# A change to a kernel

A Trainium2 kernel in Tile. Each change is traced through the code before it is run; then its result is given, and at the end why.

## The inputs

From the reference program:

~~~python
D_MODEL = 1024
BATCH = 1
SEQ = 512
DEPTH = 2
RW_HEADS = 8
RW_HEAD_DIM = 64
RW_WIDTH = RW_HEADS * RW_HEAD_DIM
RW_DECAY_RANK = 64
RW_ICLR_RANK = 64
RW_GATE_RANK = 128
RW_COLS = 3 * RW_WIDTH + RW_DECAY_RANK + RW_ICLR_RANK + RW_GATE_RANK
RW_GN_EPS = 64e-5
RET_HEADS = 4
RET_QK_DIM = 64
RET_V_DIM = 128
RET_QK_WIDTH = RET_HEADS * RET_QK_DIM
RET_V_WIDTH = RET_HEADS * RET_V_DIM
RET_COLS = 2 * RET_QK_WIDTH + 2 * RET_V_WIDTH
RET_CHUNK = 128
ROPE_BASE = 10000.0
SG_GROUPS = 4
SG_CHUNK = 128
SG_WIDTH = 512
SG_GROUP_DIM = SG_WIDTH // SG_GROUPS
SG_COLS = 2 * SG_WIDTH
N_BRANCH = 3
BRANCH_WIDTH = 512
GATE_COLS = N_BRANCH * D_MODEL
IN_COLS = RW_COLS + RET_COLS + SG_COLS + GATE_COLS
D_FF = 2816
CONV_WIDTH = 3
EPS = 1e-6
kernel_name = "hybrid_rwkv7_retention_sgu_gated_merge"
~~~

The reference program's inputs, by name, type and shape:

~~~text
x: float32 [1, 512, 1024]
norm1_g: float32 [2, 1024]
w_in: float32 [2, 1024, 7424]
rw_mu: float32 [2, 1792]
rw_w0: float32 [2, 512]
rw_w_up: float32 [2, 64, 512]
rw_a0: float32 [2, 512]
rw_a_up: float32 [2, 64, 512]
rw_g_up: float32 [2, 128, 512]
rw_k_k: float32 [2, 512]
rw_k_a: float32 [2, 512]
rw_r_k: float32 [2, 8, 64]
rw_lnx_g: float32 [2, 8, 64]
rw_lnx_b: float32 [2, 8, 64]
sg_ln_g: float32 [2, 512]
sg_ln_b: float32 [2, 512]
sg_w_s: float32 [2, 4, 128, 128]
sg_b: float32 [2, 4, 128]
w_branch: float32 [2, 3, 512, 1024]
w_out: float32 [2, 1024, 1024]
norm2_g: float32 [2, 1024]
ffn_w_up: float32 [2, 1024, 5632]
ffn_conv_w: float32 [2, 3, 5632]
ffn_conv_b: float32 [2, 5632]
ffn_w_down: float32 [2, 2816, 1024]
final_g: float32 [1024]
~~~

## The kernel

This version passes the check below. Parts that the changes do not touch are left out, as marked.

~~~python
import math
from contextlib import ExitStack, nullcontext, suppress
import numpy as np
import concourse.bass as bass
from concourse import mybir
F32 = mybir.dt.float32
F32R = mybir.dt.float32r
AF = mybir.ActivationFunctionType
ALU = mybir.AluOpType
AX = mybir.AxisListType
ADD, SUB, MUL, POW, MAX = ALU.add, ALU.subtract, ALU.mult, ALU.pow, ALU.max
L = 2
D = 1024
S = 512
NC = 4
NFF = 22
DFF = 2816
RWC, RETC, SGC = 1792, 1536, 1024
NU, NR, NFP = 31, 16, 39
FILL = (35, 2, 1)
SEQ = "0 H 0 S 0 U S U S 0 S 0 0 S 2 2 Y 0 0 2 1 2 1 2 1 2 1 2 1 2 1 1 1"
NRAW = 3
AHEAD = {None: 2, "p": 4, "r": 3, "f": 3, "u": 5}
EXP_HALF = math.exp(-0.5)
PC = {}
_o = 0
for _n, _w in (("n1", 8), ("mu", 14), ("kk", 4), ("ka", 4), ("a0", 4), ("w0", 4), ("rk", 4), ("lg", 4), ("lb", 4),
               ("n2", 8), ("cw0", 44), ("cw1", 44), ("cw2", 44), ("cb", 44), ("fg", 8), ("sg", 4), ("sb", 4)):
    PC[_n] = _o
    _o += _w
NPC = _o
CC = {}
_o = 0
for _n, _w in (("ident", 128), ("le", 128), ("bones", 128), ("ones", 1), ("bones2", 2), ("rmask", 512), ("kdec", 4), ("rdec", 2), ("mhalf", 32), ("ehalf", 1), ("eps", 1)):
    CC[_n] = _o
    _o += _w
NCC = _o
class Emit:
    def __init__(self, ctx, tc, a, plan=None):
        self.plan, self.used = plan, []
        self.raws, self.parts, self.nraw, self.npart = [], [], 0, 0
        self.pool, self.fp, self.pin, self.keep, self.turn = None, None, False, False, 4
        self.tc, self.nc, self.a = tc, tc.nc, a
        tp = lambda n, b, **k: ctx.enter_context(tc.tile_pool(name=n, bufs=b, **k))
        self.cp = tp("cp", 1)
        self.wp = tp("wp", 2)
        self.up = tp("up", NU)
        self.rg = tp("rg", NR)
        self.sp = tp("sp", 2)
        self.pa = tp("pa", 4, space=bass.MemoryType.PSUM)
        self.ps = tp("ps", 4, space=bass.MemoryType.PSUM)
        self.dp = tp("dp", 1, space=bass.MemoryType.DRAM)
        self.cnt = 0
    def nm(self, s):
        self.cnt += 1
        return f"{s}_{self.cnt}"
    def u(self, shape=(128, 512), dt=F32, n="u"):
        return self.up.tile(list(shape), dt, name=self.nm(n), tag="u")
    def acc(self, shape=(128, 512)):
        return self.pa.tile(list(shape), F32, name=self.nm("acc"), tag="acc")
    def sm(self, shape=(128, 512)):
        return self.ps.tile(list(shape), F32, name=self.nm("sm"), tag="sm")
    def small(self, shape, n="s", bufs=None):
        kw = {} if bufs is None else {"bufs": bufs}
        return self.sp.tile(list(shape), F32, name=self.nm(n), tag=n, **kw)
    def rw(self, shape, n, bufs):
        return self.rwp.tile(list(shape), F32, name=self.nm(n), tag=n, bufs=bufs)
    def r(self, shape=(128, 512), dt=F32, n="r"):
        return self.rg.tile(list(shape), dt, name=self.nm(n), tag="r")
    def unit(self, name, l, i, c0, n=512):
        at = len(self.used)
        self.used.append((name, l, i, c0, n, self.pool))
        if self.plan is None:
            self.load(self.used[at])
            self.part(self.used[at])
            return self.parts.pop()
        assert self.plan[at] == self.used[at]
        done = 0
        while self.npart < len(self.plan):
            u = self.plan[self.npart]
            if u[5] == "p" and done > 1 and self.npart > at:
                break
            done += 1
            if self.npart > at and (self.npart - at > AHEAD[u[5]] or u[5] == "f" and self.fp is None):
                break
            while self.nraw < min(self.npart + NRAW, len(self.plan)):
                self.load(self.plan[self.nraw])
            self.part(u)
        return self.parts.pop(0)
    def kept(self, i):
        if self.keep:
            self.tc.keep_in_program_order(i)
    def load(self, u):
        name, l, i, c0, n, _ = u
        raw = self.wp.tile([128, 512], F32, name=self.nm("wr"), tag="wr", bufs=NRAW)
        with self.tc.high_priority():
            self.kept(self.nc.sync.dma_start(raw[:, :n], self.a[name][l, i][:, c0:c0 + n]))
        self.raws.append(raw)
        self.nraw += 1
    def part(self, u):
        raw, n, pool = self.raws.pop(0), u[4], u[5]
        self.turn = (self.turn + 1) % 5 if pool == "p" else 4
        if pool is None or self.turn < 3:
            hi, lo = [self.wp.tile([128, 512], F32R, name=self.nm(t), tag=t, bufs=3) for t in ("wh", "wl")]
        else:
            hi, lo = [{"f": self.f, "r": self.r, "u": self.u, "p": self.u}[pool](dt=F32R, n=t) for t in ("sh", "sl")]
        with self.tc.high_priority() if pool in (None, "p") else nullcontext():
            self.kept(self.nc.scalar.copy(hi[:, :n], raw[:, :n]))
            self.kept(self.nc.vector.tensor_tensor(lo[:, :n], raw[:, :n], hi[:, :n], op=SUB))
        self.parts.append((hi, lo))
        self.npart += 1
    def split(self, src, al=None):
        al = al or self.u
        hi, lo = al(dt=F32R, n="hi"), al(dt=F32R, n="lo")
        self.nc.scalar.copy(hi, src)
        self.nc.vector.tensor_tensor(lo, src, hi, op=SUB)
        return hi, lo
    def mm3(self, ps, w, x, start, stop):
        (wh, wl), (xh, xl) = w, x
        def mm(*x, **y):
            i = self.nc.tensor.matmul(*x, **y)
            if self.pin:
                self.tc.keep_in_program_order(i)
        mm(ps, wh, xl, start=start, stop=False)
        mm(ps, wh, xh, start=False, stop=False)
        mm(ps, wl, xh, start=False, stop=stop)
    def matF(self, ps, w, xs):
        for _ in self.matFg(ps, w, xs):
            pass
    def matFg(self, ps, w, xs):
        K = len(xs)
        for k0 in range(0, K, 4):
            nk = min(4, K - k0)
            hi, lo = self.unit(*w[:3], w[3] + k0 * 128, nk * 128)
            for j in range(nk):
                k = k0 + j
                sl = slice(j * 128, j * 128 + 128)
                self.mm3(ps, (hi[:, sl], lo[:, sl]), xs[k], k == 0, k == K - 1)
            yield
    def colF(self, l, idx):
        ps = self.acc()
        self.matF(ps, ("wall", l, idx, 0), self.h)
        return ps
    def supK(self, l, idx):
        pss = [self.acc() for _ in range(NC)]
        for k in range(8):
            w = self.unit("wall", l, idx + k // 2, k % 2 * 512)
            xh, xl = self.h[k]
            for c in range(NC):
                cs = slice(c * 128, c * 128 + 128)
                self.mm3(pss[c], (xh[:, cs], xl[:, cs]), w, k == 0, k == 7)
            if k < 7:
                yield
        return pss
    def supT(self, l, idx):
        w = [self.unit("wall", l, idx + k // 2, k % 2 * 512) for k in range(8)]
        for c in range(NC):
            ps = self.acc()
            for k in range(8):
                (wh, wl), (xh, xl) = w[k], self.h[k]
                xh, xl = xh[:, c * 128:c * 128 + 128], xl[:, c * 128:c * 128 + 128]
                self.mm3(ps, (xh, xl), (wh, wl), k == 0, k == 7)
            yield c, ps
    def norm_z(self, st, xj, gname):
        g = self.p(gname, len(st["z"]))
        hi, lo = self.u(dt=F32R, n="hi"), self.u(dt=F32R, n="lo")
        self.kept(self.nc.scalar.activation(hi, xj, AF.Copy, scale=g))
        self.kept(self.nc.vector.scalar_tensor_tensor(lo, xj, g, hi, op0=MUL, op1=SUB))
        st["z"].append((hi, lo))
    def norm_sq(self, st, xj):
        sq = self.u(n="sq")
        self.kept(self.nc.scalar.activation(sq, xj, AF.Square))
        if st["acc"] is not None:
            self.kept(self.nc.vector.tensor_tensor(sq, st["acc"], sq, op=ADD))
        st["acc"] = sq
    def norm_new(self):
        return {"z": [], "acc": None}
    def norm_stats(self, st):
        nc = self.nc
        pt = self.sm((128, 4))
        for c in range(NC):
            self.tc.keep_in_program_order(nc.tensor.matmul(pt[:, c:c + 1], st["acc"][:, c * 128:c * 128 + 128], self.c("ones")[:, 0:1], start=True, stop=True))
        ms = self.small((128, 4), "ms")
        nc.vector.tensor_scalar(ms, pt, 1.0 / D, 1e-6, op0=MUL, op1=ADD)
        self.rsT = self.small((128, 4), "rs")
        nc.gpsimd.tensor_tensor(self.rsT, ms, self.c("mhalf")[:, 0:4], op=POW)
    def norm_rows(self):
        pb = self.sm()
        for c in range(NC):
            self.tc.keep_in_program_order(self.nc.tensor.transpose(pb[:, c * 128:c * 128 + 128], self.rsT[:, c:c + 1].to_broadcast([128, 128]), self.c("ident")))
        self.rsF = self.small((128, 512), "rsF", bufs=1)
        self.nc.scalar.copy(self.rsF, pb)
    def firstF(self, l, ids, st, at):
        self.h = st["z"]
        pss = [self.acc() for _ in ids]
# ... lines 196 to 205 left out
    def c(self, n):
        i = list(CC).index(n)
        end = list(CC.values())[i + 1] if i + 1 < len(CC) else NCC
        return self.con[:, CC[n]:end]
    def p(self, n, j):
        return self.pc[:, PC[n] + j:PC[n] + j + 1]
    def run(self):
        nc, tc, a, V = self.nc, self.tc, self.a, self.nc.vector
        self.con = self.cp.tile([128, NCC], F32, name="con")
        self.rst = self.cp.tile([128, 512], F32, name="rst")
        self.bonesR = self.cp.tile([128, 128], F32R, name="bonesR")
        self.ones = self.cp.tile([128, 128], F32R, name="ones")
        V.memset(self.rst, 1.0)
        wu = self.acc()
        for i in range(5):
            nc.tensor.matmul(wu[:, 0:256], self.rst[:, 0:128], self.rst[:, 256:512], start=True, stop=True)
        self.pc = self.sp.tile([128, 64], F32, name="g1", tag="g1", bufs=1)
        st = self.norm_new()
        xs = [self.u(n="x") for _ in range(8)]
        self.keep = True
        with tc.high_priority():
            tc.keep_in_program_order(nc.scalar.dma_start(self.pc[:, 0:8], a["pcols"][0][:, PC["n1"]:PC["n1"] + 8]))
            for j in range(8):
                tc.keep_in_program_order((nc.scalar if j in (1, 3) else nc.sync).dma_start(xs[j], a["xT"][:, j, :]))
                if self.plan and j in (0, 2, 3):
                    self.load(self.plan[self.nraw])
        tc.keep_in_program_order(nc.scalar.copy(self.small((128, 1), "ms"), self.rst[:, 0:1]))
        tc.keep_in_program_order(nc.scalar.copy(self.ones, self.rst[:, 0:128]))
        for step in "z0 w z1 z2 z3 w w z4 z5 w z6 z7 w s0 s1 s2 w s3 s4 s5 s6 s7".split():
            if step == "w":
                if self.plan:
                    if self.nraw == self.npart:
                        self.load(self.plan[self.nraw])
                    self.part(self.plan[self.npart])
            elif step[0] == "z":
                self.norm_z(st, xs[int(step[1])], "n1")
            else:
                self.norm_sq(st, xs[int(step[1])])
        self.keep = False
        self.load_pc(0)
        tc.keep_in_program_order(nc.scalar.dma_start(self.con, a["con"]))
        xd = [a["xT"][:, j, :] for j in range(8)]
        for l in range(L):
# ... lines 249 to 258 left out
    def load_pc(self, l):
        self.pc = self.sp.tile([128, NPC], F32, name=self.nm("pc"), tag="pc")
        self.tc.keep_in_program_order(self.nc.scalar.dma_start(self.pc, self.a["pcols"][l]))
    def mixer(self, l, nst):
        self.pool = None
        with self.tc.tile_pool(name=f"rw{l}", bufs=1) as rp:
# ... lines 265 to 267 left out
        for _ in self.filler:
            pass
        self.rp = self.tc.tile_pool(name=f"ff{l}", bufs=NFP)
        self.fp = self.rp.__enter__()
        self.gup, self.bs, self.ws = self.f(n="gup"), self.f((128, 4, 128), n="bs"), self.f((128, 4, 128), n="ws")
        with self.tc.high_priority():
            self.nc.sync.dma_start(self.gup, self.a["gup"][l])
        self.nc.sync.dma_start(self.bs.rearrange("p g i -> p (g i)"), self.a["sgb"][l:l + 1, :].to_broadcast([128, 512]))
        self.nc.sync.dma_start(self.ws, self.a["sgw"][l])
        self.pool = "f"
        sg, out = self.sgu_v(l), self.rwkv_out(l, *st)
        self.nc.vector.tensor_tensor(self.ws, self.ws, self.c("le").unsqueeze(1).to_broadcast([128, 4, 128]), op=MUL)
        self.wsp = self.split(self.ws.rearrange("p g i -> p (g i)"), self.f)
        for step in (sg, sg, out, sg, None, out, sg, out, out):
            next(step) if step else self.sgu_bias()
        yrw, ysg, mg, out, m2 = self.yrw, [], [], [], 0
        self.pool = "r"
        rest = self.sgu_u(l, range(2, 4))
        rows = iter([(None, 0, (0, 1)), (0, 1), (1, 2, (2,)), (2, 3, (3,)), (3, None)])
        for step in SEQ.split():
            if step == "S":
                ysg += self.ret_row(*next(rows))
            elif step == "H":
                self.ret_heads()
            elif step == "U":
                next(rest), next(rest)
            elif step == "Y":
                yret = self.ret_out()
            elif step == "0":
                mg.append(self.merge(l, 0, len(mg), yrw))
            elif step == "2":
                mg[m2] = self.merge(l, 2, m2, ysg, mg[m2])
                m2 += 1
            else:
                out.append(self.split(self.merge(l, 1, len(out), yret, mg[len(out)], self.nc.vector), self.f))
        return out
    def fillers(self, l):
        yield from self.gates(l)
        yield from self.ret_proj(l)
        self.ug = []
        yield from self.sgu_u(l, range(2))
    def gates(self, l):
        self.gd = {}
        for br in range(3):
            for m in range(8):
# ... lines 313 to 317 left out
                t = self.u(n="gth")
                self.nc.vector.tensor_tensor(t, pg, self.rsF, op=MUL)
                self.nc.scalar.activation(t, t, AF.Tanh, scale=0.5)
                d = self.dp.tile([128, 512], F32, name=self.nm("gd"))
                self.nc.scalar.dma_start(d, t)
                self.gd[br, m] = d
                yield
    def fill(self, n, pin=False):
        self.pin = pin
        for _ in range(n):
            next(self.filler, None)
        self.pin = False
    def f(self, shape=(128, 512), dt=F32, n="a"):
        return self.fp.tile(list(shape), dt, name=self.nm(n), tag="a")
    def rwkv(self, l, nst):
        nc, V, A, a = self.nc, self.nc.vector, self.nc.scalar, self.a
        T, P = nc.tensor, nc.gpsimd
        q8 = lambda t: t.rearrange("p (c t) -> p c t", t=64)
        pcol = lambda n, w: self.pc[:, PC[n]:PC[n] + w]
        omu = self.small((128, 14), "omu", bufs=1)
        po = self.tc.keep_in_program_order if l == 0 else lambda i: i
        po(V.tensor_scalar(omu, pcol("mu", 14), -1.0, 1.0, op0=MUL, op1=ADD))
        haw = self.small((128, 8), "haw")
        V.tensor_scalar(haw, pcol("a0", 8), 0.5, None, op0=MUL)
        hka = self.small((128, 4), "hka")
        V.tensor_scalar(hka, pcol("ka", 4), 0.5, None, op0=MUL)
        oka = self.small((128, 4), "oka")
        V.tensor_scalar(oka, pcol("ka", 4), -0.5, 1.0, op0=MUL, op1=ADD)
        nkk = self.small((128, 4), "nkk")
        V.tensor_scalar(nkk, pcol("kk", 4), -0.5, None, op0=MUL)
        n2, nw = self.small((128, 32), "n2"), self.small((128, 4, 4, 2), "nw")
        Ws = []
        for i in range(2):
            wua, s = self.u(n="wua"), self.u(dt=F32R, n="wus")
            self.tc.keep_in_program_order(nc.scalar.dma_start(wua, a["wua"][l, i]))
            A.copy(s, wua)
            Ws.append((wua, s))
        ids, at = ((12, 4, 0), (3, 4)) if l else ((12, 4, 0, 8), (6, 7))
        ready = dict(zip(ids, self.firstF(l, ids, nst, at)))
        for i, (wua, s) in enumerate(Ws):
            self.tc.keep_in_program_order(P.tensor_tensor(s[64:128, :], wua[64:128, :], s[64:128, :], op=SUB))
            Ws[i] = s
        def col(m):
            ps = ready.pop(m) if m in ready else self.colF(l, m)
            p = self.r(n="rwp")
            V.tensor_tensor(p, ps, self.rsF, op=MUL)
            t = self.r(n="rwc")
            A.activation(t, p, AF.Identity, scale=omu[:, m:m + 1])
            V.scalar_tensor_tensor(t[:, 1:], p[:, :511], self.p("mu", m), t[:, 1:], op0=MUL, op1=ADD)
            return t
# ... lines 368 to 381 left out
        GB = self.rwp.tile([128, 32, 128], F32, name=self.nm("GB"))
        F = self.rwp.tile([128, 4, 8], F32, name=self.nm("F"))
        xb, U, St = [self.rwp.tile([128, 4, 64], F32, name=self.nm(n)) for n in ("XB", "U", "S")]
        hv, po = [slice(0, 64), slice(64, 128)], self.tc.keep_in_program_order
        X, Y, BK, Vf, bv = [], [], [], [], []
        kc, rc = [], []
        def cols3(m):
            kc.append(col(4 + m))
            rc.append(col(m))
            Vf.append(col(8 + m))
# ... lines 392 to 447 left out
        def bonus(m):
            kp, r, v = kc[m], rc[m], Vf[m]
            V.scalar_tensor_tensor(kp, r, self.p("rk", m), kp, op0=MUL, op1=MUL)
            kh, kl = self.split(kp, self.r)
            pbn = self.sm()
            T.matmul(pbn, self.bonesR, kl, start=True, stop=False)
            T.matmul(pbn, self.bonesR, kh, start=False, stop=True)
            V.tensor_tensor(kp, v, pbn, op=MUL)
            bv.append(kp)
# ... lines 457 to 476 left out
        V.tensor_scalar(gd, gd, 0.5, 0.5, op0=MUL, op1=ADD)
# ... lines 478 to 482 left out
        Vt, yT, mh = [None] * 8, [], [(m, h) for m in range(4) for h in range(2)]
        def mm(o, l, r, start=False):
            po(T.matmul(o, l, r, start=start, stop=True, skip_group_check=True))
        def vpair(c):
            pv = self.sm((128, 4, 128))
            for m in range(4):
                po(T.transpose(pv[:, m, :], Vf[m][:, c * 64:c * 64 + 128], self.c("ident")))
            wp = self.rw((128, 2, 4, 64), "cs", 3)
            for i in range(2):
                Vt[c + i] = wp[:, i]
                for h in range(2):
                    A.copy(wp[hv[1 - h], i], pv[hv[i], :, 64 * h:64 * h + 64])
# ... lines 495 to 497 left out
        Q = self.sm((128, 2, 4, 64))
        for m, h in mh:
            mm(Q[hv[h], 1, m, :], Y[m][hv[1 - h], 0, 0:64], Vt[0][hv[1 - h], m, :], m == 0)
        for c in range(8):
# ... lines 502 to 524 left out
            Q = self.sm((128, 2, 4, 64)) if c < 7 else None
# ... lines 526 to 566 left out
            nc.gpsimd.tensor_tensor(rs, s2, self.c("mhalf")[:, 0:8], op=POW)
# ... lines 568 to 570 left out
    def rwkv_out(self, l, yT, bv, gd):
        nc, V, A, T, a = self.nc, self.nc.vector, self.nc.scalar, self.nc.tensor, self.a
        gw, gx = self.split(self.gup, self.f), self.split(gd, self.f)
        self.yrw = []
        for m in range(4):
            ms = slice(m * 128, m * 128 + 128)
            pt = self.sm()
            for c in range(NC):
                self.tc.keep_in_program_order(T.transpose(pt[:, c * 128:c * 128 + 128], yT[c][:, ms], self.c("ident")))
            t = self.f(n="yF")
            A.activation(t, pt, AF.Identity, scale=self.p("lg", m), bias=self.p("lb", m))
            V.tensor_tensor(t, t, bv[m], op=ADD)
            pg = self.sm()
            self.mm3(pg, (gw[0][:, ms], gw[1][:, ms]), gx, True, True)
            V.tensor_tensor(t, t, pg, op=MUL)
            self.yrw.append(self.split(t, self.f))
            yield
    def solve(self, G, n2):
        V, A, T = self.nc.vector, self.nc.scalar, self.nc.tensor
        flat = lambda t: t.rearrange("p t s -> p (t s)")
        po = self.tc.keep_in_program_order
        grp = [slice(32 * i, 32 * i + 32) for i in range(4)]
        def diag(d):
            for i, R in enumerate(grp):
                g = G[R, :, 32 * (i % 2):32 * (i % 2) + 32]
                o, s = (d[R], g) if d is GD else (g, d[R])
                if i < 2:
                    A.copy(o, s)
                else:
                    self.nc.gpsimd.tensor_copy(o, s)
        GD = self.rw((128, 32, 32), "cs", 3)
# ... lines 602 to 604 left out
        NS = self.rw((128, 32, 32), "cs", 3)
        TS = self.rw((128, 32, 32), "cs", 3)
        TMP = self.rwp.tile([128, 288], F32, name=self.nm("TMP"))
# ... lines 608 to 611 left out
        V.transpose(nu, n2)
        V.tensor_tensor(NS, NS, nu.unsqueeze(1).to_broadcast([128, 32, 32]), op=MUL)
        for k in range(31):
            r, c = 31 - k, k + 1
            tmp = TMP[:, :r * c].rearrange("p (r c) -> p r c", c=c)
            V.tensor_tensor(tmp, NS[:, k + 1:, k:k + 1].to_broadcast([128, r, c]),
                            TS[:, k:k + 1, :c].to_broadcast([128, r, c]), op=MUL)
            V.tensor_tensor(TS[:, k + 1:, :c], TS[:, k + 1:, :c], tmp, op=ADD)
        V.tensor_tensor(TS, TS, nu.unsqueeze(2).to_broadcast([128, 32, 32]), op=MUL)
        TD = self.rw((128, 32, 32), "cs", 3)
        V.transpose(TD.rearrange("p u s -> p s u"), TS.rearrange("p t s -> p s t"))
        TT = self.rw((128, 32, 32), "cs", 3)
        V.transpose(TT.rearrange("p u t -> p t u"), TS)
        diag(TT)
        lo = [slice(64 * h, 64 * h + 32) for h in range(2)]
        hi = [slice(64 * h + 32, 64 * h + 64) for h in range(2)]
        self.fill(FILL[0])
        zs = [self.r((128, 16, 32), n="zs") for _ in range(2)]
        z = [[self.sm((128, 16, 32)) for _ in range(2)] for _ in range(2)]
        for g, i in [(g, i) for g in range(2) for i in range(16)]:
            for h in range(2):
                po(T.matmul(z[g][h][(hi, lo)[i % 2][h], i, :], G[lo[h], 16 * g + i, 32:64], TD[lo[h], 16 * g + i, :], start=True, stop=True))
        for g in range(2):
            for h in range(2):
                for e in range(2):
                    (V.tensor_copy if h else A.copy)(zs[g][hi[h], e::2], z[g][h][(hi, lo)[e][h], e::2])
        self.fill(FILL[1], True)
        pt = [[self.sm((128, 16, 32)) for _ in range(2)] for _ in range(2)]
        for g, i in [(g, i) for g in range(2) for i in range(16)]:
            for h in range(2):
                po(T.matmul(pt[g][h][(lo, hi)[i % 2][h], i, :], zs[g][hi[h], i, :], TT[hi[h], 16 * g + i, :], start=True, stop=True))
        for g in range(2):
            for h in range(2):
                for e in range(2):
                    (V.tensor_copy if h else A.copy)(G[lo[h], 16 * g + e:16 * g + 16:2, 32:64], pt[g][h][(lo, hi)[e][h], e::2])
    def ret_proj(self, l):
        nc, V, A, a = self.nc, self.nc.vector, self.nc.scalar, self.a
        pss = yield from self.supK(l, 14)
        self.ro, self.vt, self.yg, self.R, self.Rc, self.sc = [], [], [], None, None, None
        qs = [self.u(n="qs") for _ in pss]
        for c, ps in enumerate(pss):
            A.activation(qs[c], ps, AF.Identity, scale=self.rsT[:, c:c + 1])
        yield
        rot, pss = self.rotate(l, qs), []
        del qs
        for i, out in ((18, self.vt), (22, self.yg)):
            g = self.supK(l, i)
            while True:
                try:
                    next(g)
                except StopIteration as e:
                    pss = e.value
                    break
                next(rot, None)
                yield
            for c, ps in enumerate(pss):
                t = self.u(n="vt")
                A.activation(t, ps, AF.Identity, scale=self.rsT[:, c:c + 1])
                if i == 22:
                    th = self.u(n="sth")
                    A.activation(th, t, AF.Tanh, scale=0.5)
                    V.scalar_tensor_tensor(t, th, 1.0, t, op0=ADD, op1=MUL)
                out.append(t)
            yield
    def rotate(self, l, qs):
        nc, V, a, po = self.nc, self.nc.vector, self.a, self.tc.keep_in_program_order
        for c in range(NC):
            s = qs.pop(0)
            if c % 2 == 0:
                tab = [self.u((128, 2, 256), n="tab") for _ in range(2)]
# ... lines 682 to 684 left out
            Cc, Ss = [t[:, c % 2, :].rearrange("p (h d) -> p h d", d=32) for t in tab]
            o = self.u(n="ro")
            ov = o.rearrange("p (h e d) -> p h e d", e=2, d=32)
            b = self.u((128, 8, 2, 32), n="rb_")
            po(V.tensor_tensor(ov, src, Cc.unsqueeze(2).to_broadcast([128, 8, 2, 32]), op=MUL))
            po(V.tensor_tensor(b[:, :, 0, :], src[:, :, 1, :], Ss, op=MUL))
            yield
            po(V.tensor_tensor(b[:, :, 1, :], src[:, :, 0, :], Ss, op=MUL))
            po(V.tensor_tensor(ov[:, :, 0, :], ov[:, :, 0, :], b[:, :, 0, :], op=SUB))
            po(V.tensor_tensor(ov[:, :, 1, :], ov[:, :, 1, :], b[:, :, 1, :], op=ADD))
            self.ro.append(o)
            yield
    def ret_heads(self):
        A, V, T, po = self.nc.scalar, self.nc.vector, self.nc.tensor, self.tc.keep_in_program_order
        self.qF, self.kF = [], []
        for j in range(4):
            pt = self.sm((128, 4, 128))
            for c in range(NC):
                po(T.transpose(pt[:, c, :], self.ro[c][:, j * 128:j * 128 + 128], self.c("ident")))
            t = self.r((128, 4, 128), n="qF" if j < 2 else "kF")
            (V.tensor_copy if j % 2 else A.copy)(t, pt)
            (self.qF if j < 2 else self.kF).append(t)
        self.kd = []
        for c in range(NC - 1):
            kd = self.r((128, 4, 64), n="kd")
            V.tensor_tensor(kd, self.ro[c][:, 256:512].rearrange("p (h d) -> p h d", d=64),
                            self.c("kdec").unsqueeze(2).to_broadcast([128, 4, 64]), op=MUL)
            self.kd.append(kd)
    def ret_row(self, read, score, gates=()):
        nc, V, A, T, po = self.nc, self.nc.vector, self.nc.scalar, self.nc.tensor, self.tc.keep_in_program_order
        hv = [slice(0, 64), slice(64, 128)]
        out = [self.sgu_out(g) for g in gates]
        R, X, hd = self.R, [self.sm((128, 4, 128)) for _ in range(2)], [(j, h) for j in range(2) for h in range(2)]
        new = [True, True]
        def mm(h, i, lhsT, rhs, stop=True):
            po(T.matmul(X[h][:, i, :], lhsT, rhs, start=new[h], stop=stop, skip_group_check=True))
            new[h] = False
        if read is not None:
            v, g = self.vt[read], self.yg[read]
            for j, h in hd:
                i = 2 * j + h
                mm(h, j, self.sc[:, j, h, :], v[:, 128 * i:128 * i + 128], read == 0)
            for j, h in hd if read else ():
                mm(h, j, self.qF[j][hv[h], read, :], self.Rc[hv[h], j, :])
        if score is not None:
            for j, h in hd:
                mm(h, 2 + j, self.kF[j][hv[h], score, :], self.qF[j][hv[h], score, :])
        if read is not None:
            y = self.u((128, 2, 2, 128), n="ry")
            for h in range(2):
                A.copy(y[:, :, h, :], X[h][:, 0:2, :])
        if score is not None:
            sc = self.u((128, 2, 2, 128), n="sc")
            rm = self.c("rmask").rearrange("p (j h i) -> p j h i", h=2, i=128)
            for h in range(2):
                V.tensor_tensor(sc[:, :, h, :], X[h][:, 2:4, :], rm[:, :, h, :], op=MUL)
            self.sc, self.Rc = sc, R
            if score < NC - 1:
                kd, v = self.kd.pop(0), self.vt[score]
                pk = self.sm((128, 2, 128))
                for j, h in hd:
                    i = 2 * j + h
                    po(T.matmul(pk[hv[h], j, :], kd[:, i, :], v[:, 128 * i:128 * i + 128], start=j == 0, stop=True, skip_group_check=True))
                Rn = self.small((128, 2, 128), "R")
                for j in range(2):
                    if score == 0:
                        V.tensor_copy(Rn[:, j, :], pk[:, j, :])
                    else:
                        V.scalar_tensor_tensor(Rn[:, j, :], R[:, j, :], self.c("rdec")[:, j:j + 1], pk[:, j, :], op0=MUL, op1=ADD)
                self.R = Rn
        if read is not None:
            y = y.rearrange("p j h e -> p (j h) e")
            sq = self.u((128, 4, 128), n="rsq")
            A.activation(sq, y, AF.Square)
            ss = self.small((128, 4), "rss")
            V.tensor_reduce(ss, sq, axis=AX.X, op=ADD)
            V.tensor_scalar(ss, ss, 4.0 / 128, 4e-6, op0=MUL, op1=ADD)
            rr = self.small((128, 4), "rrr")
            nc.gpsimd.tensor_tensor(rr, ss, self.c("mhalf")[:, 0:4], op=POW)
            for i in range(4):
                o = g[:, 128 * i:128 * i + 128]
                V.scalar_tensor_tensor(o, y[:, i, :], rr[:, i:i + 1], o, op0=MUL, op1=MUL)
        return out
    def ret_out(self):
        out = []
        for h in range(4):
            pt = self.sm()
            for c in range(NC):
                self.tc.keep_in_program_order(self.nc.tensor.transpose(pt[:, c * 128:c * 128 + 128], self.yg[c][:, h * 128:h * 128 + 128], self.c("ident")))
            out.append(self.split(pt, self.f))
        return out
    def sgu_v(self, l):
        nc, V, A, a = self.nc, self.nc.vector, self.nc.scalar, self.a
        self.vg = []
        for c, ps in self.supT(l, 30):
            v = self.r(n="sgv")
            A.activation(v, ps, AF.Gelu, scale=self.rsT[:, c:c + 1])
            st = self.small((128, 6), "bst")
            V.bn_stats(st, v)
            mv = self.small((128, 2), "bmv")
            V.bn_aggr(mv, st)
            ve = self.small((128, 1), "bve")
            V.tensor_scalar(ve, mv[:, 1:2], 1e-6, None, op0=ADD)
            rs = self.small((128, 1), "brs")
            nc.gpsimd.tensor_tensor(rs, ve, self.c("mhalf")[:, 0:1], op=POW)
            V.tensor_scalar(v, v, mv[:, 0:1], rs[:, 0:1], op0=SUB, op1=MUL)
            self.vg.append(v)
            yield
    def sgu_u(self, l, gs):
        for g in gs:
            pu = self.acc()
            f = self.matFg(pu, ("wall", l, 26 + g, 0), self.h)
            next(f)
            yield
            next(f)
            ug = self.u(n="sgu")
            self.nc.vector.tensor_tensor(ug, pu, self.rsF, op=MUL)
            self.nc.scalar.activation(ug, ug, AF.Gelu)
            self.ug.append(ug)
            yield
    def sgu_bias(self):
        nc, V = self.nc, self.nc.vector
        bs = self.bs
        pb = self.sm((128, 4, 128))
        for i in (1, 0):
            nc.tensor.matmul(pb, self.ones, self.wsp[i], start=i == 1, stop=i == 0)
        for g in range(4):
            V.scalar_tensor_tensor(bs[:, g, :], pb[:, g, :], self.p("sb", g), bs[:, g, :], op0=MUL, op1=ADD)
    def sgu_out(self, g):
        V, T = self.nc.vector, self.nc.tensor
        pm = self.sm((128, 4, 128))
        for c in range(NC):
            self.tc.keep_in_program_order(T.matmul(pm[:, c, :], self.vg[c][:, g * 128:g * 128 + 128], self.ws[:, g, :], start=True, stop=True))
        t = self.u((128, 4, 128), n="sgm")
        V.scalar_tensor_tensor(t, pm, self.p("sg", g), self.bs[:, g, :].unsqueeze(1).to_broadcast([128, 4, 128]), op0=MUL, op1=ADD)
        t2 = t.rearrange("p c i -> p (c i)")
        V.tensor_tensor(t2, t2, self.ug[g], op=MUL)
        return self.split(t2, self.f)
    def merge(self, l, br, m, y, sum=None, add=None):
        nc = self.nc
        t = self.f(n="gth")
        nc.gpsimd.dma_start(t, self.gd[br, m])
        ps = self.acc()
        self.matF(ps, ("wall", l, 58 + br * 4 + m // 2, m % 2 * 512), y)
        nc.vector.scalar_tensor_tensor(t, t, 1.0, ps, op0=ADD, op1=MUL)
        if sum is None:
            return t
        (add or nc.gpsimd).tensor_tensor(sum, sum, t, op=ADD)
        return sum
    def wout(self, l, mg, xd, st):
        nc, V = self.nc, self.nc.vector
# ... lines 836 to 846 left out
    def ffn_up(self, l, st):
        nc, V, A = self.nc, self.nc.vector, self.nc.scalar
        nt = [0]
        def at():
            nt[0] += 1
            return (self.f if nt[0] <= NFP else self.r)(dt=F32R, n="ah")
# ... lines 853 to 875 left out
    def ffn_down(self, l, act, x, st):
        nc, V = self.nc, self.nc.vector
# ... lines 878 to 880 left out
        for m in range(8):
# ... lines 882 to 889 left out
            if l < L - 1:
                d = self.dp.tile([128, 512], F32, name=self.nm("xd"))
# ... lines 892 to 894 left out
    def finish(self, l, act, x, acc):
        nc, V, A, T = self.nc, self.nc.vector, self.nc.scalar, self.nc.tensor
        self.pool = "u"
        w = [self.unit("wdn", l, 7, k * 512, min(512, DFF - k * 512)) for k in range(6)]
        po = self.tc.keep_in_program_order
        pt = self.sm((128, 4))
        hs = [slice(0, 256), slice(256, 512)]
        pss, gx = [self.acc((128, 256)) for _ in range(2)], []
        def prod(h, k0, k1):
            for k in range(k0, k1):
                ks = slice(k % 4 * 128, k % 4 * 128 + 128)
                (wh, wl), (xh, xl) = w[k // 4], act[k]
                self.mm3(pss[h], (wh[:, ks], wl[:, ks]), (xh[:, hs[h]], xl[:, hs[h]]), k == 0, k == NFF - 1)
        def square(h):
            sq = self.u((128, 256), n="sq")
            for e in range(2):
                es = slice(128 * e, 128 * e + 128)
                xi = x[7][:, 256 * h + 128 * e:256 * h + 128 * e + 128]
                po(V.scalar_tensor_tensor(xi, pss[h][:, es], 0.5, xi, op0=MUL, op1=ADD))
                po(A.activation(sq[:, es], xi, AF.Square))
            return sq
        def stats(h, sq):
            for e in range(2):
                c = 2 * h + e
                po(T.matmul(pt[:, c:c + 1], sq[:, 128 * e:128 * e + 128], self.c("ones"), start=False, stop=True, skip_group_check=True))
            ms, rs = self.small((128, 2), "ms"), self.small((128, 2), "rs")
            po(A.activation(ms, pt[:, 2 * h:2 * h + 2], AF.Sqrt, scale=1.0 / D, bias=self.c("eps")))
            po(V.reciprocal(rs, ms))
            return rs
        def out(h, rs):
            pb = [self.sm((128, 256)) for _ in range(1 + h)]
            for p in pb:
                for e in range(2):
                    po(T.transpose(p[:, 128 * e:128 * e + 128], rs[:, e:e + 1].to_broadcast([128, 128]), self.c("ident")))
            return pb
        def scale(h, pb):
            if gx:
                pbs = self.u((128, 256), n="pbs")
                po(A.copy(pbs, pb[1]))
            order = (0, 2, 1, 3, 4, 5, 6, 7) if gx else range(8)
            for j in order:
                t = self.u((128, 256), n="o")
                if gx and j < 2:
                    nc.gpsimd.tensor_tensor(t, gx[j], pbs, op=MUL)
                else:
                    po(V.scalar_tensor_tensor(t, x[j][:, hs[h]], self.p("fg", j), pb[0], op0=MUL, op1=MUL))
                (nc.scalar if j in (1, 4, 6) else nc.sync).dma_start(self.a["out"][:, j, hs[h]], t)
        self.pin = True
        prod(0, 0, 8)
        for c in range(NC):
            po(T.matmul(pt[:, c:c + 1], acc[:, 128 * c:128 * c + 128], self.c("ones"), start=c == 0, stop=False, skip_group_check=True))
        prod(0, 8, NFF)
        sq = square(0)
# ... lines 948 to 957 left out
        rs = stats(1, square(1))
        scale(1, out(1, rs))
_INV_FREQ = [float.fromhex(s) for s in (
    "0x1.0000000000000p+0 0x1.7c65c60000000p-1 0x1.1a9f260000000p-1 0x1.a3f4960000000p-2 "
    "0x1.3803020000000p-2 0x1.cfa0800000000p-3 0x1.5875480000000p-3 0x1.ffd7080000000p-4 "
    "0x1.7c47540000000p-4 0x1.1a88860000000p-4 0x1.a3d2fc0000000p-5 0x1.37ea0a0000000p-5 "
    "0x1.cf7b660000000p-6 0x1.5859b60000000p-6 0x1.ffae120000000p-7 0x1.7c28e60000000p-7 "
    "0x1.1a71ec0000000p-7 0x1.a3b1680000000p-8 0x1.37d1120000000p-8 0x1.cf56460000000p-9 "
    "0x1.583e260000000p-9 0x1.ff85260000000p-10 0x1.7c0a780000000p-10 0x1.1a5b4a0000000p-10 "
    "0x1.a38fca0000000p-11 0x1.37b8240000000p-11 0x1.cf31380000000p-12 0x1.5822940000000p-12 "
    "0x1.ff5c2c0000000p-13 0x1.7bec160000000p-13 0x1.1a44b60000000p-13 0x1.a36e2e0000000p-14").split()]
def _constants():
    i = np.arange(128)
    con = {}
    con["ident"] = np.eye(128)
    le = (i[:, None] <= i[None, :]).astype(np.float64)
    con["le"] = le
    con["bones"] = ((i[:, None] // 64) == (i[None, :] // 64)).astype(np.float64)
    con["ones"] = np.ones((128, 1))
    con["bones2"] = ((i[:, None] // 64) == np.arange(2)[None]).astype(np.float64)
    lg = np.log(1.0 - 2.0 ** (-5.0 - np.arange(4))).astype(np.float32).astype(np.float64)
    rm = le[:, None, :] * np.exp(-(i[:, None, None] + 1.0) * lg[None, :, None]) * 0.125
    con["rmask"] = rm.reshape(128, 512)
    con["kdec"] = np.exp((127.0 - i[:, None]) * lg[None]) * 0.125
    con["rdec"] = np.exp(128.0 * lg)[2 * np.arange(2)[None] + i[:, None] // 64]
    con["mhalf"] = np.full((128, 32), -0.5)
    con["eps"] = np.full((128, 1), 1e-6)
    con["ehalf"] = np.full((128, 1), -0.5 * EXP_HALF)
    c = np.concatenate([con[n] for n in CC], 1).astype(np.float32)
    ang = np.arange(S, dtype=np.float32)[:, None] * np.asarray(_INV_FREQ, np.float32)[None]
    cs = np.stack([np.cos(ang.astype(np.float64)), np.sin(ang.astype(np.float64))], 0)
    qd = np.exp((np.arange(S) % 128 + 1.0)[:, None] * lg[None])
    q = cs[:, :, None, :] * qd[None, :, :, None]
    k = np.repeat(cs[:, :, None, :], 4, 2)
    rot = np.stack([q, k], 2).reshape(2, 4, 128, 256).transpose(2, 0, 1, 3)
    return c, np.ascontiguousarray(rot).astype(np.float32)
def _chunks(w):
    K, N = w.shape
    return w.reshape(K // 128, 128, N // 128, 128).transpose(2, 1, 0, 3).reshape(N // 128, 128, K)
def _tblock(w):
    return w.reshape(4, 2, 128, 512).transpose(0, 2, 1, 3).reshape(4, 128, 1024)
def _cols(v):
    return v.reshape(-1, 128).T
def _layout(i):
    wall, wdn, pcols = [], [], []
    for l in range(L):
        w = i["w_in"][l]
        b = RWC + RETC
        gate0 = b + SGC
        parts = [_chunks(w[:, :RWC])]
        for j in range(3):
            parts.append(_tblock(w[:, RWC + 512 * j:RWC + 512 * j + 512]))
        parts.append(_chunks(w[:, b:b + 512]))
        parts.append(_tblock(w[:, b + 512:b + 1024]))
        parts.append(_chunks(w[:, gate0:]))
        for j in range(3):
            parts.append(_chunks(i["w_branch"][l, j]).reshape(4, 2, 128, 512).transpose(0, 2, 1, 3).reshape(4, 128, 1024))
        parts.append(_chunks(i["w_out"][l]))
        parts.append(_chunks(i["ffn_w_up"][l]).reshape(2, NFF, 128, 1024).transpose(1, 0, 2, 3).reshape(2 * NFF, 128, 1024))
        wall.append(np.concatenate(parts, 0))
        wdn.append(_chunks(i["ffn_w_down"][l]))
        c = {"n1": i["norm1_g"][l], "mu": i["rw_mu"][l], "kk": i["rw_k_k"][l], "ka": i["rw_k_a"][l], "a0": i["rw_a0"][l], "w0": i["rw_w0"][l],
             "rk": i["rw_r_k"][l], "lg": i["rw_lnx_g"][l], "lb": i["rw_lnx_b"][l], "n2": i["norm2_g"][l],
             "cw0": i["ffn_conv_w"][l, 0], "cw1": i["ffn_conv_w"][l, 1], "cw2": i["ffn_conv_w"][l, 2],
             "cb": i["ffn_conv_b"][l], "fg": i["final_g"], "sg": i["sg_ln_g"][l], "sb": i["sg_ln_b"][l]}
        pcols.append(np.concatenate([_cols(c[n]) for n in PC], 1))
    con, rot = _constants()
    return {
        "xT": i["x"][0].T.reshape(8, 128, S).transpose(1, 0, 2),
        "con": con, "rot": rot,
        "wall": np.stack(wall), "wdn": np.stack(wdn), "pcols": np.stack(pcols),
        "wua": np.stack([np.concatenate([i[n]] * 2, 1) for n in ("rw_w_up", "rw_a_up")], 1), "gup": i["rw_g_up"],
        "sgb": i["sg_b"].reshape(L, 512),
        "sgw": i["sg_w_s"].transpose(0, 3, 1, 2),
    }
class _Noted(Exception):
    pass
def kernel(**inputs):
    import concourse.bacc as _bacc
    import concourse.tile as _tile
    from concourse.bass_utils import run_bass_kernel_spmd as _run
    arrays = {n: np.ascontiguousarray(v) for n, v in _layout({n: np.asarray(v) for n, v in inputs.items()}).items()}
    plan = None
    for last in (False, True):
        nc = _bacc.Bacc("TRN2", target_bir_lowering=False, num_devices=1)
        args = {n: nc.dram_tensor(n, v.shape, F32, kind="ExternalInput").ap() for n, v in arrays.items()}
        args["out"] = nc.dram_tensor("out", (128, 8, S), F32, kind="ExternalOutput").ap()
# ... lines 1045 to 1051 left out
    y = r.results[0]["out"]
    return np.ascontiguousarray(y.transpose(1, 0, 2).reshape(D, S).T)[None]
~~~

## The check

Each version is built for the chip and then run in the instruction-level simulator with its race detector on. The run must end, and the outputs must be finite and agree with the reference within bounds. A version can fail by a data race, a semaphore race, a deadlock, NaN or inf, wrong values, a read of memory that it has not written, or a refusal by the build. The simulator fills memory that was never written with NaN and refuses most reads of bytes that still belong to an earlier tile. Tile gives a tile its slot at its first write; tiles of one tag take their slots in the order in which the code first writes them, while other ready work may be reordered; a deadlock over slots is found when the kernel is built.

## Change 1, to the kernel above

~~~diff
--- before.py
+++ after.py
@@ -18,7 +18,7 @@
 RWC, RETC, SGC = 1792, 1536, 1024
 NU, NR, NFP = 31, 16, 39
 FILL = (35, 2, 1)
-SEQ = "0 H 0 S 0 U S U S 0 S 0 0 S 2 2 Y 0 0 2 1 2 1 2 1 2 1 2 1 2 1 1 1"
+SEQ = "K 0 H 0 S 0 U S U S 0 S 0 0 S 2 2 Y 0 0 2 1 2 1 2 1 2 1 2 1 2 1 1 1"
 NRAW = 3
 AHEAD = {None: 2, "p": 4, "r": 3, "f": 3, "u": 5}
 EXP_HALF = math.exp(-0.5)
@@ -31,7 +31,7 @@
 NPC = _o
 CC = {}
 _o = 0
-for _n, _w in (("ident", 128), ("le", 128), ("bones", 128), ("ones", 1), ("bones2", 2), ("rmask", 512), ("kdec", 4), ("rdec", 2), ("mhalf", 32), ("ehalf", 1), ("eps", 1)):
+for _n, _w in (("ident", 128), ("le", 128), ("bones", 128), ("ones", 1), ("bones2", 2), ("spare", 6), ("mhalf", 32), ("ehalf", 1), ("eps", 1)):
     CC[_n] = _o
     _o += _w
 NCC = _o
@@ -287,6 +287,8 @@
         for step in SEQ.split():
             if step == "S":
                 ysg += self.ret_row(*next(rows))
+            elif step == "K":
+                self.ret_states()
             elif step == "H":
                 self.ret_heads()
             elif step == "U":
@@ -647,7 +649,7 @@
     def ret_proj(self, l):
         nc, V, A, a = self.nc, self.nc.vector, self.nc.scalar, self.a
         pss = yield from self.supK(l, 14)
-        self.ro, self.vt, self.yg, self.R, self.Rc, self.sc = [], [], [], None, None, None
+        self.ro, self.vt, self.yg, self.sc = [], [], [], None
         qs = [self.u(n="qs") for _ in pss]
         for c, ps in enumerate(pss):
             A.activation(qs[c], ps, AF.Identity, scale=self.rsT[:, c:c + 1])
@@ -704,54 +706,66 @@
             t = self.r((128, 4, 128), n="qF" if j < 2 else "kF")
             (V.tensor_copy if j % 2 else A.copy)(t, pt)
             (self.qF if j < 2 else self.kF).append(t)
-        self.kd = []
-        for c in range(NC - 1):
-            kd = self.r((128, 4, 64), n="kd")
-            V.tensor_tensor(kd, self.ro[c][:, 256:512].rearrange("p (h d) -> p h d", d=64),
-                            self.c("kdec").unsqueeze(2).to_broadcast([128, 4, 64]), op=MUL)
-            self.kd.append(kd)
+    def ret_states(self):
+        nc, V, T, po = self.nc, self.nc.vector, self.nc.tensor, self.tc.keep_in_program_order
+        hv = [slice(0, 64), slice(64, 128)]
+        Rt = [self.u((128, 2, 2, 128), n="R") for _ in range(4)]
+        self.Rs = [None] + [Rt[n // 2][:, n % 2] for n in range(7)]
+        vs = [self.u((128, 2, 2, 128), n="vs") for _ in range(2)]
+        self.vs = [vs[c // 2][:, c % 2] for c in range(NC)]
+        for c in range(NC):
+            for h in range(2):
+                nc.scalar.dma_start(self.vs[c][hv[h]], self.vt[c][hv[1 - h]].rearrange("p (j h e) -> p j h e", h=2, e=128)[:, :, h, :])
+        pk = [self.sm((128, 2, 2, 128)) for _ in range(4)]
+        at = lambda n: pk[n // 4 * 2 + n % 2][:, n // 2 % 2]
+        for n0 in (0, 4):
+            for s in range(2):
+                for i in range(4):
+                    j, h = i // 2, i % 2
+                    for n in (n0 + 2 * s, n0 + 2 * s + 1):
+                        if n == 7:
+                            continue
+                        c, p = n // 2, n % 2
+                        k, v = self.ro[c][hv[p], 256 + 64 * i:320 + 64 * i], self.vt[c][hv[p], 128 * i:128 * i + 128]
+                        po(T.matmul(at(n)[hv[h], j, :], k, v, start=s == j == 0, stop=True, skip_group_check=True))
+        for n in range(7):
+            if n == 0:
+                V.tensor_copy(self.Rs[1], at(0))
+            else:
+                V.tensor_tensor(self.Rs[n + 1], self.Rs[n], at(n), op=ADD)
     def ret_row(self, read, score, gates=()):
         nc, V, A, T, po = self.nc, self.nc.vector, self.nc.scalar, self.nc.tensor, self.tc.keep_in_program_order
         hv = [slice(0, 64), slice(64, 128)]
         out = [self.sgu_out(g) for g in gates]
-        R, X, hd = self.R, [self.sm((128, 4, 128)) for _ in range(2)], [(j, h) for j in range(2) for h in range(2)]
-        new = [True, True]
-        def mm(h, i, lhsT, rhs, stop=True):
-            po(T.matmul(X[h][:, i, :], lhsT, rhs, start=new[h], stop=stop, skip_group_check=True))
-            new[h] = False
+        X, new = [self.sm((128, 4, 128)) for _ in range(2)], [[True, True], [True, True]]
+        hd = [(j, p, h) for j in range(2) for p in range(2) for h in range(2)]
+        def mm(h, q, o, lhsT, rhs, stop=True):
+            po(T.matmul(o, lhsT, rhs, start=new[h][q], stop=stop, skip_group_check=True))
+            new[h][q] = False
         if read is not None:
             v, g = self.vt[read], self.yg[read]
-            for j, h in hd:
+            for j, p, h in hd:
                 i = 2 * j + h
-                mm(h, j, self.sc[:, j, h, :], v[:, 128 * i:128 * i + 128], read == 0)
-            for j, h in hd if read else ():
-                mm(h, j, self.qF[j][hv[h], read, :], self.Rc[hv[h], j, :])
+                w = v[hv[p], 128 * i:128 * i + 128] if p == h else self.vs[read][hv[h], j, :]
+                mm(h, p, X[h][hv[p], j, :], self.sc[hv[h], j, p, :], w, read == p == 0)
+            for j, p, h in hd:
+                if read or p:
+                    mm(h, p, X[h][hv[p], j, :], self.qF[j][hv[h], read, 64 * p:64 * p + 64], self.Rs[2 * read + p][hv[h], j, :])
         if score is not None:
-            for j, h in hd:
-                mm(h, 2 + j, self.kF[j][hv[h], score, :], self.qF[j][hv[h], score, :])
+            for j, p, h in hd:
+                ts = slice(64 * p, 64 * p + 64)
+                mm(h, h, X[h][hv[h], 2 + j, ts], self.kF[j][hv[h], score, ts], self.qF[j][hv[h], score, ts])
         if read is not None:
             y = self.u((128, 2, 2, 128), n="ry")
             for h in range(2):
                 A.copy(y[:, :, h, :], X[h][:, 0:2, :])
         if score is not None:
-            sc = self.u((128, 2, 2, 128), n="sc")
-            rm = self.c("rmask").rearrange("p (j h i) -> p j h i", h=2, i=128)
+            sc = self.u((128, 2, 2, 64), n="sc")
             for h in range(2):
-                V.tensor_tensor(sc[:, :, h, :], X[h][:, 2:4, :], rm[:, :, h, :], op=MUL)
-            self.sc, self.Rc = sc, R
-            if score < NC - 1:
-                kd, v = self.kd.pop(0), self.vt[score]
-                pk = self.sm((128, 2, 128))
-                for j, h in hd:
-                    i = 2 * j + h
-                    po(T.matmul(pk[hv[h], j, :], kd[:, i, :], v[:, 128 * i:128 * i + 128], start=j == 0, stop=True, skip_group_check=True))
-                Rn = self.small((128, 2, 128), "R")
-                for j in range(2):
-                    if score == 0:
-                        V.tensor_copy(Rn[:, j, :], pk[:, j, :])
-                    else:
-                        V.scalar_tensor_tensor(Rn[:, j, :], R[:, j, :], self.c("rdec")[:, j:j + 1], pk[:, j, :], op0=MUL, op1=ADD)
-                self.R = Rn
+                le = self.c("le")[hv[h], 64 * h:64 * h + 64].unsqueeze(1).to_broadcast([64, 4, 64])
+                V.tensor_tensor(sc[hv[h]].rearrange("q j p t -> q (j p) t"),
+                                X[h][hv[h], 2:4, :].rearrange("q j (p t) -> q (j p) t", t=64), le, op=MUL)
+            self.sc = sc
         if read is not None:
             y = y.rearrange("p j h e -> p (j h) e")
             sq = self.u((128, 4, 128), n="rsq")
@@ -976,19 +990,16 @@
     con["ones"] = np.ones((128, 1))
     con["bones2"] = ((i[:, None] // 64) == np.arange(2)[None]).astype(np.float64)
     lg = np.log(1.0 - 2.0 ** (-5.0 - np.arange(4))).astype(np.float32).astype(np.float64)
-    rm = le[:, None, :] * np.exp(-(i[:, None, None] + 1.0) * lg[None, :, None]) * 0.125
-    con["rmask"] = rm.reshape(128, 512)
-    con["kdec"] = np.exp((127.0 - i[:, None]) * lg[None]) * 0.125
-    con["rdec"] = np.exp(128.0 * lg)[2 * np.arange(2)[None] + i[:, None] // 64]
+    con["spare"] = np.zeros((128, 6))
     con["mhalf"] = np.full((128, 32), -0.5)
     con["eps"] = np.full((128, 1), 1e-6)
     con["ehalf"] = np.full((128, 1), -0.5 * EXP_HALF)
     c = np.concatenate([con[n] for n in CC], 1).astype(np.float32)
     ang = np.arange(S, dtype=np.float32)[:, None] * np.asarray(_INV_FREQ, np.float32)[None]
     cs = np.stack([np.cos(ang.astype(np.float64)), np.sin(ang.astype(np.float64))], 0)
-    qd = np.exp((np.arange(S) % 128 + 1.0)[:, None] * lg[None])
-    q = cs[:, :, None, :] * qd[None, :, :, None]
-    k = np.repeat(cs[:, :, None, :], 4, 2)
+    td = np.exp((np.arange(S) + 1.0 - S // 2)[:, None] * lg[None])
+    q = cs[:, :, None, :] * td[None, :, :, None]
+    k = cs[:, :, None, :] / td[None, :, :, None] * 0.125
     rot = np.stack([q, k], 2).reshape(2, 4, 128, 256).transpose(2, 0, 1, 3)
     return c, np.ascontiguousarray(rot).astype(np.float32)
 def _chunks(w):
~~~

### Trace

1. The hunks in order.
 - `SEQ` gains a leading `K`.
 - `CC` drops `rmask`, `kdec`, `rdec` and gains `spare` (6 columns). `mixer` dispatches `K` to `ret_states`.
 - `ret_proj` no longer sets `R` and `Rc`.
 - `ret_heads` loses the three `kd` tiles of tag `r`.
 - `ret_states` is new. It takes four `R` tiles and two `vs` tiles, each 128x512 F32, all of tag `u`. It takes four `sm` tiles, issues eight DMAs on the scalar queue and 56 half-array matmuls, and adds up a running sum on VectorE.
 - `ret_row` works on 64-row halves, reading `Rs`, `vs` and a masked `sc` of 64 columns.
 - The host tables move all decay into q and k.

2. Do the removed names have readers left? `rmask`, `kdec`, `rdec`, `self.kd`, `self.R` and `self.Rc` were read in `ret_heads` and `ret_row`, and all those lines are replaced. `c()` takes the next name's offset as its end, so `bones2` ends at `spare` and `mhalf` is still 32 wide. The host concatenates `con[n] for n in CC`, and `spare` is 128x6, so the widths agree. This closes.

3. Is the arithmetic right? With g the log decay, q carries exp((t+1-256)g) and k carries exp(-(t+1-256)g)*0.125, so a product gives exp((t-s)g)*0.125. The old form had exp((t+1)g) times exp(-(s+1)g)*0.125 inside a chunk, which is the same. The steepest g is about -0.0317, and over 256 steps the factor reaches about exp(8.1), harmless in fp32. The state needs no decay, so `Rs[n+1] = Rs[n] + at(n)` is right.

4. Which rows does each score product use? For h=0, p=1 the output is `X[0][0:64, 2+j, 64:128]`, from keys 64..127 of the chunk. `sc[0:64, j, 1, :]` then meets `self.vs[read][0:64, j, :]`. The DMA filled that from `vt[c][64:128]`, with head index h in the view. For h=1, p=0 it is `vs[64:128]` from `vt[0:64]`. For p == h, `v[hv[p]]` already sits on the right rows. The mask `le[hv[h], 64*h:64*h+64]` is the same triangle in both halves. Operands start on matching partitions.

5. PSUM flags in `ret_states`: n=0 gives tile 0 slot 0, n=1 tile 1 slot 0, n=2 tile 0 slot 1, n=4 tile 2, n=6 tile 2 slot 1, n=5 tile 3. `start=s == j == 0` fires once per tile for each h, whose output quadrants are `hv[h]`. The Trainium skill's PSUM page says a first matmul clears the bits of the whole bank over the quadrants written. Slot 1 and j=1 come later without a start and overwrite clear bits. Tile index parity equals p, so a bank sees one row group only. This is sound.

6. The flags in `ret_row`: `new[h][q]` follows `X[h]` by output half. On a read row with p=0 and p=1, the first touch of each half starts, and later columns overwrite. Scores go through `mm(h, h, ...)` into half h, already cleared, or start there when `read` is None. The row group is always h for `X[h]`. Nothing is lost here either.

7. Now slots of tag `u`, where `NU` is 31. Who is live when `K` begins?
 - `norm_z` takes `hi` and `lo` from `self.u`, and eight pairs make 16 tiles. `firstF` sets `self.h = st["z"]`. They are read again by `rest = self.sgu_u(l, range(2, 4))` in the later `U` steps, so all 16 are live.
 - `self.ro`: four `ro` tiles, read by `ret_heads` in the later `H`.
 - `self.vt`: four; `self.yg`: four; both read in `S` steps or later.
 - `self.ug`: two from `sgu_u(l, range(2))`, read by `sgu_out` in the first `S`.
 The sum is 16+4+4+4+2 = 30. One slot is free.

8. Does the count fit the passing code? There `H` takes only tags `sm` and `r`, then frees the four `ro`, leaving 26 before the first `S` asks for `u` tiles. Thirty under a limit of 31 is consistent.

9. What does `K` ask for? In first-write order: `vs[0]` by DMA, `vs[1]` by DMA, then `Rt[0]` by `V.tensor_copy(self.Rs[1], at(0))`... `Rt[0]` holds n=0 and n=1, so `Rs[1]` is its first half. `Rt[1]` follows at `Rs[3]`, then `Rt[2]` and `Rt[3]`. `vs[0]` takes slot 31. `vs[1]` would be the 32nd tile, and `Rt[0]` is behind it. All six would need 36.

10. Could a slot be freed by work after `K`?
 - `ro` is freed only after the transposes of `ret_heads`. Each needs `pt = self.sm(...)`, and tag `sm` has four buffers. The four `pk` tiles are first written before it and hold all four. Each `pk` is released after its reads at `tensor_copy` or `tensor_tensor(self.Rs[n + 1], ...)`, which need `Rt` slots. Those wait behind `vs[1]`. So `ro` waits for `sm`, `sm` for `Rt`, and `Rt` for a `u` slot.
 - `vt`, `yg` and `ug` need the `S` or `Y` steps, which also need `sm` tiles.

11. Could `h` be freed by reordering, since the `U` matmuls are unpinned and use tag `acc`? Every one of the 16 tiles is read by group 3 as well as group 2. Units of pool `r` take their weights from tag `r`, whose first writes keep code order. With `AHEAD["r"] = 3`, the units of three merges and the first of group 2 are prepared by merge `0` before `H`. The weight parts for group 3 come after the `qF`/`kF` tiles of `H`, which cannot be written while `pt` has no slot. Group 3 also comes behind the second `ug`'s order in the code. So no `h` tile is released.

12. Could an earlier holder give back a slot late and rescue this? Filler temporaries (`sth`, `tab`, `rb_`, `qs`, `gth`) are not in the 30. The initial `x` tiles are not counted either. Parts of `rotate` and `wout` are left out, but the 30 rests on printed readers alone.

13. Other places: the new scalar-queue DMAs stay in SBUF and keep partitions in dim 0; Tile makes them wait for `vt`. No new illegal operand appears: the VectorE adds take one PSUM input each.

14. Weighing: the arithmetic, flags and layout hold. The slot cycle through tags `u` and `sm` is present in layer 0 on any schedule that keeps first-write order, and it is met while the kernel is built. The forecast is a deadlock over slots.

Verdict before the run: it deadlocks (chance of passing: 5 in 100).

### Result

The version deadlocked.

~~~text
DeadlockException: Deadlock detected!
Tile vs_762_4034 (needed by I-4039, InstDMACopy from kernel.py::718) is waiting for a slot of tag 'u' of pool 'up' (bufs=31); all of that tag's slots are held by hi_14_116, hi_18_124, hi_20_128, hi_22_132, hi_28_144, hi_30_148, hi_35_158, hi_37_162, lo_15_117, lo_19_125, lo_21_129, lo_23_133, lo_29_145, lo_31_149, lo_36_159, lo_38_163, ro_580_3181, ro_592_3285, ro_603_3370, ro_615_3453, sgu_667_3691, sgu_669_3719, vs_761_4033, vt_620_3475, vt_621_3477, vt_622_3479, vt_623_3481, vt_652_3634, vt_654_3639, vt_656_3644, vt_658_3649.
Tile wr_798_4194 (needed by I-4195, InstDMACopy from kernel.py::97) is waiting for a slot of tag 'wr' of pool 'wp' (bufs=3); all of that tag's slots are held by wr_705_3796, wr_769_4085, wr_782_4135.
Tile sm_772_4104 (needed by I-4105, InstMatmult from kernel.py::705) is waiting for a slot of tag 'sm' of pool 'ps' (bufs=4); all of that tag's slots are held by sm_763_4043, sm_764_4044, sm_765_4045, sm_766_4046.
If the tiles on a line above must be live at the same time, raise bufs= for their tag or give some of them another tag.
  line 1056, in kernel: with suppress(_Noted), _tile.TileContext(nc, schedule_with_timeline_sim=True) as tc, ExitStack() as ctx:
~~~

## Trying a fix

Steps 7, 9 and 10 found this fault: `vs_762` is the 32nd tile for `bufs=31`, after 16 `hi`/`lo`, 4 `ro`, 8 `vt`, 2 `sgu` and `vs_761`; `sm_772` waits behind four held `sm` tiles, `sm_763` to `sm_766`. Moving `vs` and `Rt` to tag `a` breaks the cycle.

~~~diff
--- before.py
+++ after.py
@@ -710,7 +710,7 @@
         nc, V, T, po = self.nc, self.nc.vector, self.nc.tensor, self.tc.keep_in_program_order
         hv = [slice(0, 64), slice(64, 128)]
-        Rt = [self.u((128, 2, 2, 128), n="R") for _ in range(4)]
+        Rt = [self.f((128, 2, 2, 128), n="R") for _ in range(4)]
         self.Rs = [None] + [Rt[n // 2][:, n % 2] for n in range(7)]
-        vs = [self.u((128, 2, 2, 128), n="vs") for _ in range(2)]
+        vs = [self.f((128, 2, 2, 128), n="vs") for _ in range(2)]
         self.vs = [vs[c // 2][:, c % 2] for c in range(NC)]
         for c in range(NC):
~~~

At `K`, tag `a` keeps `bs`, `ws` and eight `yrw` tiles, so six more make 16 of 39. By the last `S`, eight `yrw`, six `mg`, eight `ysg` and these six make 28; even eight `yret` tiles and two merge temporaries only reach 38. Tag `u` returns to its old load, and no pool grows. The remaining risk is a fault in the new half-row reads, or a holder in the left-out lines, that the deadlock hid. Chance of passing: 84 in 100.

The patched version passed the check.

The pass confirms that moving both groups to tag `a` cures the fault for the check; the patched version was not run on a chip. Neither changed line was tried alone. The change is whole; spare slots of `NFP` are spent. Raising `NU` is untried. The forecast's "these six make 28" overcounts: the last `S` reads only `Rt[2]`, `Rt[3]` and `vs[1]`, so 25.

## Why change 1 failed

Tile hands out the slots of a tag at first write, in code order, so a stage may wait for a slot only if what frees one can run without the work that waits and without the slots that this work keeps held. Before the change, `H` came first and took only tags `sm` and `r`: its `pt` tiles drained into `r` and released `ro` before `S` asked for tag `u`, while the state `R` had a tag of its own in `sp`. With `K` in front, the four `pk` tiles hold all of tag `sm` until the `Rt` tiles get slots behind `vs[1]`, and the `pt` tiles, whose transposes must run before `ro` is released, wait for `sm`.

On a chip. The build stops while the instructions are being ordered, so no program exists and nothing reaches a chip.

The trace in hindsight. Steps 7, 9 and 10 decided it and hold: 30 live tiles, a 31-slot tag, and `sm` held by `pk`.

Step 1 is false in "56 half-array matmuls": the loops give 2 x 2 x 4 x 2 = 32, less 4 skipped at `n == 7`, so 28.

Step 11 gives a reason that holds nothing back in "Group 3 also comes behind the second `ug`'s order": its matmuls write `pu`, tag `acc`, and the `ug` ahead of its own is group 2's, the third. Its conclusion holds, since all 16 `hi`/`lo` appear among the holders.

Step 12 set the temporaries aside while parts of `rotate` and `wout` were not printed; the message's holder list settles that none of them held a slot.

To carry over. When a new stage is put in front of the one that frees a tag's tiles, count the live tiles of that tag there, and check whether the freeing stage needs slots of another tag that the new stage holds until it gets its own.
